# A change to a kernel

A Trainium2 kernel in Tile. Each change is traced through the code before it is run; then its result is given, and at the end why.

## The inputs

From the reference program:

~~~python
D_MODEL = 1024
BATCH = 1
SEQ = 1024
DEPTH = 1
CHUNK = 64
Q_BLOCK = 128
MIX = D_MODEL
W_LRU = MIX // 2
LRU_BLOCKS = 8
LRU_BW = W_LRU // LRU_BLOCKS
LRU_C = 8.0
CONV_A = 4
SB_HEADS = 4
SB_DH = MIX // 4 // SB_HEADS
SB_W = SB_HEADS * SB_DH
DF_HEADS = 4
DF_DV = MIX // 4 // DF_HEADS
DF_DQK = DF_DV // 2
DF_W = DF_HEADS * DF_DV
D_FF = ((8 * D_MODEL // 3 + 255) // 256) * 256
CONV_FF = 3
EPS = 1e-6
IN_SIZES = [W_LRU, W_LRU, SB_W, SB_W, SB_W, DF_W, DF_W, DF_W]
P_IN = sum(IN_SIZES)
kernel_name = 'hybrid_rglru_stickbreak_diffattn_convffn'
_drawn_inputs = setup_inputs
def setup_inputs(seed: int = 0) -> dict:
    key = jax.random.key(seed)
    ks = jax.random.split(key, 24)
    f32 = jnp.float32
    def nrm(k, shape, fan_in):
        return jax.random.normal(k, shape, f32) * (fan_in ** -0.5)
    def gain(k, shape):
        return 1.0 + 0.02 * jax.random.normal(k, shape, f32)
    def small(k, shape):
        return 0.01 * jax.random.normal(k, shape, f32)
    a_c = jax.random.uniform(ks[8], (DEPTH, W_LRU), f32, minval=0.9, maxval=0.999)
    a_base = a_c ** (1.0 / LRU_C)
    return {
        'x': jax.random.normal(ks[0], (BATCH, SEQ, D_MODEL), f32),
        'norm1_g': gain(ks[1], (DEPTH, D_MODEL)),
        'w_in': nrm(ks[2], (DEPTH, D_MODEL, P_IN), D_MODEL),
        'conv_a_w': nrm(ks[3], (DEPTH, CONV_A, W_LRU), CONV_A),
        'conv_a_b': small(ks[4], (DEPTH, W_LRU)),
        'w_rgate': nrm(ks[5], (DEPTH, LRU_BLOCKS, LRU_BW, LRU_BW), LRU_BW),
        'b_rgate': small(ks[6], (DEPTH, W_LRU)),
        'w_igate': nrm(ks[7], (DEPTH, LRU_BLOCKS, LRU_BW, LRU_BW), LRU_BW),
        'b_igate': small(ks[9], (DEPTH, W_LRU)),
        'lru_lambda': jnp.log(a_base) - jnp.log1p(-a_base),
        'lam_q1': 0.1 * jax.random.normal(ks[10], (DEPTH, DF_DQK), f32),
        'lam_k1': 0.1 * jax.random.normal(ks[11], (DEPTH, DF_DQK), f32),
        'lam_q2': 0.1 * jax.random.normal(ks[12], (DEPTH, DF_DQK), f32),
        'lam_k2': 0.1 * jax.random.normal(ks[13], (DEPTH, DF_DQK), f32),
        'subln_g': gain(ks[14], (DEPTH, DF_DV)),
        'w_out': nrm(ks[15], (DEPTH, MIX, D_MODEL), MIX),
        'norm2_g': gain(ks[16], (DEPTH, D_MODEL)),
        'w_ff_up': nrm(ks[17], (DEPTH, D_MODEL, 2 * D_FF), D_MODEL),
        'conv_ff_w': nrm(ks[18], (DEPTH, CONV_FF, 2 * D_FF), CONV_FF),
        'conv_ff_b': small(ks[19], (DEPTH, 2 * D_FF)),
        'w_ff_down': nrm(ks[20], (DEPTH, D_FF, D_MODEL), D_FF),
        'final_g': gain(ks[21], (D_MODEL,)),
    }
def setup_inputs(seed=0):
    import zlib
    import numpy as np
    out = dict(_drawn_inputs(seed))
    spreads = {}
    factors = {'norm1_g': 2.986,
     'b_rgate': 31.432,
     'b_igate': 30.299,
     'lam_q2': 200.0,
     'subln_g': 26.122,
     'norm2_g': 4.36,
     'conv_ff_b': 23.028,
     'final_g': 20.753,
     'conv_a_b': 3.01}
    for name, (base, spread) in spreads.items():
        noise = np.random.default_rng([zlib.crc32(name.encode()), seed]).standard_normal(out[name].shape)
        drawn = base * np.exp(spread * noise) if base else spread * noise
        out[name] = __import__('jax').numpy.asarray(drawn.astype(out[name].dtype))
    for name, factor in factors.items():
        out[name] = (out[name] * factor).astype(out[name].dtype)
    return out
~~~

## The kernel

This version passes the check below. Parts that the changes do not touch are left out, as marked.

~~~python
from contextlib import ExitStack
import concourse.bass as bass
import concourse.tile as tile
from concourse import bass_utils, mybir
from concourse.masks import make_identity
from concourse._compat import with_exitstack
F32 = mybir.dt.float32
F32R = mybir.dt.float32r
I32 = mybir.dt.int32
AF = mybir.ActivationFunctionType
ALU = mybir.AluOpType
PSUM = bass.MemoryType.PSUM
DRAM = bass.MemoryType.DRAM
P = 128
S = 1024
D = 1024
KT = D // P
HALF = 512
EPS = 1e-6
D_FF = 2816
NF = D_FF // P
LRU_C = 8.0
DF_SCALE = 32.0 ** -0.5
SB_SCALE = 64.0 ** -0.5
SLOPES = [2.0 ** (-2.0 * (h + 1)) for h in range(4)]
BIG = 1.0e30
LAM_INIT = 0.8 - 0.6 * 1.0
RSQRT_SEED = 0x5F3759DF
WARM = 14
WARM_T = 4
START = "n0 n1 t0 n2 t1 n3 t2 s1 t3 n4 s2 n5 t4 n6 t5 n7 s3 t6 t7".split()
VECTOR_HI = range(3, 23)
QUOTA = [5.0] * 32 + [4.0] * 16 + [4.8] * 10 + [0.0] * 6
CHORES = (1, 1, 2, 2, 2, 2, 2, 2)
P_COPY = "AAAAAAAA"
REST = (0, 1, 1, 1, 1, 9, 0, 0)
@with_exitstack
def hybrid_trunk(ctx: ExitStack, tc: tile.TileContext, x, norm1_g, w_in, conv_a_w, conv_a_b,
# ... lines 39 to 42 left out
    class Ordered:
        def __init__(self, engine):
            self.engine, self.before = engine, None
        def __getattr__(self, name):
            emit = getattr(self.engine, name)
            def call(*args, **kw):
                ins = emit(*args, **kw)
                if in_order[0]:
                    if self.before is not None:
                        tc.add_manual_dep(ins.ins, self.before.name,
                                          mybir.DependencyInfo(mybir.DependencyClass.NoSync,
                                                               mybir.DependencyReason.DATA),
                                          reason="written order")
                    self.before = ins.ins
                return ins
            return call
    V, A, T = Ordered(nc.vector), Ordered(nc.scalar), Ordered(nc.tensor)
    G = nc.gpsimd
    const = ctx.enter_context(tc.tile_pool(name="const", bufs=1))
    small = ctx.enter_context(tc.tile_pool(name="small", bufs=4))
    big = ctx.enter_context(tc.tile_pool(name="big", bufs=6))
    wst = ctx.enter_context(tc.tile_pool(name="wst", bufs=2))
    dram = ctx.enter_context(tc.tile_pool(name="dram", bufs=1, space=DRAM))
    ps2 = ctx.enter_context(tc.tile_pool(name="ps2", bufs=2, space=PSUM))
    bc = ExitStack()
    ps1 = bc.enter_context(tc.tile_pool(name="ps1", bufs=1, space=PSUM))
    table_use = [None]
    def act(*args, **kw):
        ins = A.activation(*args, **kw)
        if table_use[0] is not None:
            tc.add_manual_dep(ins.ins, table_use[0].name,
                              mybir.DependencyInfo(mybir.DependencyClass.NoSync, mybir.DependencyReason.DATA),
                              reason="table order")
        table_use[0] = ins.ins
    def b16(name, shape=(P, 8, HALF), dt=F32R):
        return big.tile(list(shape), dt, tag="b16", name=name)
    def two_banks(name):
        return ps2.tile([P, S], F32, tag="two", name=name)
    def bank_t(name):
        return ps1.tile([P, HALF], F32, tag="tp", name=name, bufs=3)
# ... lines 83 to 89 left out
    def add_cols(name, w2d, c0, dst=None):
        job_no[name] = len(jobs)
        jobs.append((name, w2d[:, c0:c0 + P].rearrange("(k p) c -> p k c", p=P), True, dst))
    def add_row(name, w2d, k, dst=None):
        job_no[name] = len(jobs)
        jobs.append((name, w2d[k * P:(k + 1) * P, :], False, dst))
    def load_to(n):
        while dma_done[0] < min(n, len(jobs)):
            name, src, cols, _ = jobs[dma_done[0]]
            shape = [P, 8, P] if cols else [P, D]
            if name in direct:
                raw = keep_dst["raw"](name)
            else:
                raw = wst.tile(shape, F32, tag="wraw", name=f"raw_{name}")
            nc.sync.dma_start(raw, src)
            raws[dma_done[0]] = raw
            dma_done[0] += 1
    def split_to(n):
        load_to(n)
        while split_done[0] < min(n, len(jobs)):
# ... lines 110 to 112 left out
            if dst is None:
                hi = wst.tile(shape, F32R, tag="whi", name=f"hi_{name}")
                lo = wst.tile(shape, F32R, tag="wlo", name=f"lo_{name}")
# ... lines 116 to 125 left out
    def weights(name):
        n = job_no[name]
        split_to(n + 1)
        load_to(n + 2)
        return parts.pop(name)
    def ahead(name, more=1):
        n = job_no[name]
        split_to(n + 1 + more)
        load_to(n + 3)
    FT = {}
# ... lines 136 to 143 left out
    def third():
        w = b16("third", (P, 2, 8, P))
        return w[:, 0], w[:, 1]
    for nm in first + later:
        add_cols(nm, w_in[0], FT[nm], third if nm == first[2] else None)
    STREAM = [6, 0, 1, 7, 4]
    KEEP = [2, 5, 3]
# ... lines 151 to 160 left out
    NH = NF // 2
    FO = [f for i in range(NH) for f in (i, i + NH)]
    ident = const.tile([P, P], F32, name="ident")
    make_identity(nc, ident)
    zero = const.tile([P, P], F32, name="zero")
    bones = const.tile([P, 2], F32, name="bones")
    pcol = const.tile([P, 32], F32, name="pcol")
    fcol = const.tile([P, 4 * 44], F32, name="fcol")
    gsub = const.tile([P, 1], F32, name="gsub")
    nlam = const.tile([P, 1], F32, name="nlam")
    spc = const.tile([P, 8], F32, name="spc")
    dfs = const.tile([P, 2], F32, name="dfs")
    eps = const.tile([P, 1], F32, name="eps")
    G.memset(eps, EPS)
    warm = const.tile([P, 1], F32, name="warm")
# ... lines 176 to 188 left out
    def rsqrt_start(xt, junk, scale):
        ss = small.tile([P, 1], F32, tag="ss", name="ss")
        A.activation(junk, xt, AF.Square, accum_out=ss)
        v = small.tile([P, 1], F32, tag="rv", name="rv")
        y = small.tile([P, 1], F32, tag="ry", name="ry")
        A.activation(y, ss, AF.Sqrt, scale=scale, bias=eps)
        V.tensor_scalar(v, ss, scale, EPS, ALU.mult, ALU.add)
        return v, y
    def rsqrt_end(v, y):
        q = small.tile([P, 1], F32, tag="rq", name="rq")
        V.reciprocal(y, y)
        V.scalar_tensor_tensor(q, y, y, v, ALU.mult, ALU.mult)
        V.tensor_scalar(q, q, -0.5, 1.5, ALU.mult, ALU.add)
        V.tensor_tensor(y, y, q, ALU.mult)
        return y
    def rsqrt_bits(ss, n, scale):
        v = small.tile([P, n], F32, tag="bv", name="bv", bufs=2)
        y = small.tile([P, n], F32, tag="by", name="by", bufs=2)
        q = small.tile([P, n], F32, tag="bq", name="bq", bufs=2)
# ... lines 208 to 216 left out
    def transpose_split(xg, hh, hl, t):
        q = (t % 4) * P
        for j in range(2):
            ps = bank_t(f"tp_{t}_{j}").rearrange("p (a b) -> p a b", a=4)
            for k in range(4):
                T.transpose(out=ps[:, k, :], in_=xg[:, (4 * j + k) * P:(4 * j + k + 1) * P], identity=ident)
            h = hh[:, 4 * j:4 * j + 4, q:q + P]
            A.copy(h, ps)
            V.tensor_tensor(hl[:, 4 * j:4 * j + 4, q:q + P], ps, h, ALU.subtract)
# ... lines 226 to 228 left out
    rec = rec_stack.enter_context(tc.tile_pool(name="rec", bufs=1))
    att = att_stack.enter_context(tc.tile_pool(name="att", bufs=1, side="right"))
    def at4(name):
        return att.tile([P, S + 8], F32, tag="at", name=name, bufs=7)
    def lr(name):
        return rec.tile([P, S + 8], F32, tag="lr", name=name, bufs=5)
    def c2(name, dt=F32R):
        return att.tile([P, HALF], dt, tag="c2", name=name, bufs=6)
    wm = ps1.tile([P, P], F32, tag="av", name="warm")
    for _ in range(WARM):
        T.matmul(wm[:, 0:P], lhsT=zero, rhs=zero, start=True, stop=True)
    gb1 = rec.tile([P, S], F32, tag="o", name="gb1", bufs=2)
    xts = []
    for t in range(8):
        if t < 4:
            xt = lr(f"x1_{t}")[:, 0:D]
        else:
            xt = att.tile([P, D], F32, tag="vt", name=f"x1_{t}", bufs=3) if t < 7 else at4(f"x1_{t}")[:, 0:D]
# ... lines 247 to 256 left out
    def mm3(ps, hi, lo, k, h, cs):
        T.matmul(ps, lhsT=hi[:, k, :], rhs=hTh[h][:, k, cs], start=(k == 0), stop=False)
        T.matmul(ps, lhsT=hi[:, k, :], rhs=hTl[h][:, k, cs], start=False, stop=False)
        T.matmul(ps, lhsT=lo[:, k, :], rhs=hTh[h][:, k, cs], start=False, stop=(k == KT - 1))
# ... lines 261 to 309 left out
    def setup_tab():
        tabi = at4("tabi")[:, 0:S].bitcast(I32)
        G.iota(tabi, pattern=[[-1, S]], base=896, channel_multiplier=1)
        V.tensor_copy(tab, tabi)
        V.scalar_tensor_tensor(tab, tab, -1.0, tab, ALU.mult, ALU.max)
        G.memset(tab[0:64, S - 64:S], BIG)
    qk = {}
    def keep_qk(key, scale):
        kind, slot, p = key[0], {"q": 0, "k": 2}[key[1]], int(key[2])
        def consume(h, ps):
            if (kind, p) not in qk:
                qk[kind, p] = b16(f"qk_{kind}{p}", (P, 4, S))
            cs = slice(h * HALF, (h + 1) * HALF)
            hi, lo = qk[kind, p][:, slot, cs], qk[kind, p][:, slot + 1, cs]
            if scale is None:
                A.copy(hi, ps)
                V.tensor_tensor(lo, ps, hi, ALU.subtract)
            else:
                A.activation(hi, ps, AF.Identity, scale=scale)
                V.scalar_tensor_tensor(lo, ps, scale, hi, ALU.mult, ALU.subtract)
        return consume
    vts = {}
    def values(key):
        def consume(h, ps):
            if h == 0:
                vts[key] = att.tile([P, 8, 2, 64], F32, tag="vt", name=f"v_{key}", bufs=3)
            sf = c2(f"vf_{key}_{h}", F32)
            A.copy(sf, ps)
            tp = bank_t(f"vp_{key}_{h}")
            for tb in range(4):
                T.transpose(out=tp[:, tb * P:(tb + 1) * P], in_=sf[:, tb * P:(tb + 1) * P], identity=ident)
            A.copy(vts[key][:, 4 * h:4 * h + 4, :, :], tp.rearrange("p (a b c) -> p a b c", a=4, b=2))
        return consume
# ... lines 343 to 345 left out
    def chore(n=1):
        for _ in range(n):
            if not chores:
                return
            if next(chores[0], "end") == "end":
                chores.pop(0)
# ... lines 352 to 367 left out
    def branch_y(c):
        def consume(h, ps):
            if h == 0:
                lru[c]["ya"] = lr(f"ya_{c}")
            A.copy(lru[c]["ya"][:, h * HALF:(h + 1) * HALF], ps)
            if h == 1:
                (chores if c < 3 else last_scan).append(recur_scan(c))
        return consume
    def recur_gates(c):
# ... lines 377 to 385 left out
        for nm in ("r", "i"):
            raw = st["w" + nm]
            gh = att.tile([P, P], F32R, tag="gw", name=f"gh{nm}_{c}", bufs=4)
            gl = att.tile([P, P], F32R, tag="gw", name=f"gl{nm}_{c}", bufs=4)
# ... lines 390 to 438 left out
    def store_mixed(kt, o, name, heads_apart=False):
        md = dram.tile([2, P, S], F32, name=f"m_{kt}")
# ... lines 441 to 466 left out
    def project(name):
        hi, lo = weights(name)
        for h in range(2):
            ps = bank_t(f"pj_{name}_{h}")
            for k in range(KT):
                mm3(ps, hi, lo, k, h, slice(0, HALF))
                if h == 0 and k == 5:
                    ahead(name)
                if k == KT - 1:
                    consumers[name](h, ps)
                yield
    def start_three(names, between):
        w = [parts.pop(nm) for nm in names]
        ps = [two_banks(f"pj_{nm}") for nm in names[:2]]
        for h in range(2):
            for i, nm in enumerate(names):
                bank = ps[i][:, h * HALF:(h + 1) * HALF] if i < 2 else bank_t(f"pj_{nm}_{h}")
                for k in range(KT):
                    mm3(bank, *w[i], k, h, slice(0, HALF))
                consumers[nm](h, bank)
                for fn in between.get((h, i), ()):
                    fn()
    done = set(first)
    def all_projections():
        for nm in later:
            yield from project(nm)
            done.add(nm)
    filler = all_projections()
    fed = [0]
    def fill_to(n):
        while fed[0] < n:
            fed[0] += 1
            next(filler, None)
    def need(*names):
        while not all(n in done for n in names):
            fed[0] += 1
            if next(filler, "end") == "end":
                return
# ... lines 505 to 522 left out
    def scores(kind, p, i, outs_, rows):
        W = P * (i + 1)
        t = qk[kind, p]
        for c0 in range(0, W, 512):
            n = max(256, min(512, W - c0))
            for m, (a, b) in enumerate(((0, 2), (0, 3), (1, 2))):
                for ps, r in outs_:
                    T.matmul(ps[:, c0:c0 + n], lhsT=t[r:r + rows, a, i * P:(i + 1) * P],
                             rhs=t[r:r + rows, b, c0:c0 + n], start=(m == 0), stop=(m == 2))
    sums = {}
    second = {}
    def part_a(kind, h, i, n):
        W = P * (i + 1)
        p, hh = h // 2, h % 2
        if kind == "d":
            mn = small.tile([P, 2], F32, tag="mn", name=f"mn_{h}_{i}")
            if (h % 2, i) == (0, 0):
                sums[h // 2] = small.tile([P, 16], F32, tag="s1", name=f"s1_{h // 2}", bufs=2)
            s1 = sums[h // 2][:, 8 * (h % 2) + i:8 * (h % 2) + i + 1]
            s2 = small.tile([P, 1], F32, tag="s2", name=f"s2_{h}_{i}")
            es = []
            pss = [two_banks(f"sd_{h}_{i}_{sub}") for sub in range(2)]
            scores(kind, p, i, [(ps, 64 * hh + 32 * sub) for sub, ps in enumerate(pss)], 32)
            for sub, ps in enumerate(pss):
                e = at4(f"e_{h}_{i}_{sub}")
                V.tensor_tensor_reduce(e[:, 0:W], ps[:, 0:W], tab[:, S - W:S], SLOPES[h], 3.0 * BIG,
# ... lines 549 to 571 left out
        held[n] = (gam, bet)
        yield
    def part_b(kind, h, i, held):
        W = P * (i + 1)
# ... lines 576 to 586 left out
    def weighted(ptiles, vt, hh, j, put, name, nh):
        av = ps1.tile([P, P], F32, tag="av", name=f"av_{name}")
        held = []
        def gather(c, pt):
            for b in (2, 3, 0, 1):
                kb, qi = 1 - b // 2, b % 2
                if c == j and b == 0:
                    continue
                T.matmul(av[64 * qi:64 * qi + 64, :], lhsT=vt[:, 2 * c + kb, hh, :], rhs=pt[:, b * P:(b + 1) * P],
                         start=(c == 0 and kb == 0), stop=(c == j and kb == qi))
# ... lines 597 to 617 left out
    def put_split(o, hh, j):
        def put(av):
            A.copy(o[:, 512 * hh + P * j:512 * hh + P * j + P], av)
        return put
    def put_plain(o, hh, j):
        def put(av):
            for qi in range(2):
                c0 = P * (2 * j + qi)
                (V.tensor_copy if (hh, j) == (1, 2) else A.copy)(o[64 * hh:64 * hh + 64, c0:c0 + P], av[64 * qi:64 * qi + 64, :])
        return put
    def sub_norm(p, o):
# ... lines 629 to 638 left out
        m2 = small.tile([P, 16], F32, tag="m2", name=f"m2_{p}", bufs=2)
# ... lines 640 to 659 left out
    tiles = [("d", h, i) for h in range(4) for i in range(8)]
# ... lines 661 to 665 left out
    def load_mixed():
        for g in range(4):
            mixed[g] = b16(f"mx{g}", (P, 8, 2, 256))
        for g in range(4):
            for kt in STREAM + KEEP[:-2]:
                if kt in mix_dram:
                    load_mixed_tile(g, kt)
                elif g == 0:
                    late.append(kt)
    def load_mixed_tile(g, kt):
        cs = slice(g * 256, (g + 1) * 256)
        nc.sync.dma_start(mixed[g][:, kt].bitcast(F32), mix_dram[kt][:, :, cs].rearrange("a p s -> p a s"))
# ... lines 678 to 692 left out
    held = {}
# ... lines 694 to 696 left out
    def drain(gen):
        for _ in gen:
            pass
    def tile_a(n):
        if n >= len(tiles):
            return
        kind, h, i = tiles[n]
        yield from part_a(kind, h, i, n)
    quota = 0.0
    drain(tile_a(0))
    for n, (kind, h, i) in enumerate(tiles):
# ... lines 708 to 738 left out
        for at, pc_ in enumerate(sched):
# ... lines 740 to 746 left out
        if i % 2 == 1:
# ... lines 748 to 751 left out
            if outs[kind, p] is None:
                outs[kind, p] = rec.tile([P, S], F32, tag="o", name=f"o_{kind}{p}", bufs=2)
# ... lines 754 to 767 left out
    ff = ctx.enter_context(tc.tile_pool(name="ff", bufs=1, side="right"))
    def x4(name, shape=(P, 8, P), dt=F32R):
        return ff.tile(list(shape), dt, tag="x4", name=name, bufs=6)
    def sc(name, shape=(P, 8, P), dt=F32):
        return ff.tile(list(shape), dt, tag="sc", name=name, bufs=2)
    def cv_t(name):
        return ff.tile([P, S], F32, tag="cv", name=name, bufs=2)
    def w2_t(i, name, shape=(P, D), dt=F32):
        return ff.tile(list(shape), dt, tag=f"w2{i}", name=name)
    def snap(tag, name, n=HALF):
        return ff.tile([P, n], F32, tag=tag, name=name)
# ... lines 779 to 784 left out
    def load_ff():
        nc.sync.dma_start(gb2, norm2_g.broadcast_to([P, D]))
        nc.sync.dma_start(frows[0], cfw[0:88])
        nc.sync.dma_start(frows[1][0:44], cfw[88:132])
        nc.sync.dma_start(frows[1][44:88], cfb)
    def setup_ff():
        for j in range(2):
            pf = bank_t(f"pf{j}")
            T.transpose(out=pf[:, 0:88], in_=frows[j], identity=ident[0:88, 0:88])
            V.tensor_copy(fcol[:, 88 * j:88 * j + 88], pf[:, 0:88])
    x2_dram = dram.tile([4, P, D], F32, name="x2_dram")
    qdram = [dram.tile([7, 2, P, HALF], F32, name=f"qd_{i}") for i in range((NH + 1) // 2)]
    hns = {}
    B = {}
    started = {}
    def norm2_add(t, ps):
        V.tensor_tensor(acc[t], acc[t], ps, ALU.add)
        ss = small.tile([P, 1], F32, tag="ss", name="ss")
        y = small.tile([P, 1], F32, tag="ry", name="ry")
        A.activation(ps, acc[t], AF.Square, accum_out=ss)
        A.activation(y, ss, AF.Sqrt, scale=1.0 / D, bias=eps)
        started[t] = (ss, y)
    def norm2_r(t):
        ss, y = started[t]
        v = small.tile([P, 1], F32, tag="rv", name="rv")
        V.tensor_scalar(v, ss, 1.0 / D, EPS, ALU.mult, ALU.add)
        started[t] = rsqrt_end(v, y)
    def norm2_x(t):
        hns[t] = cv_t(f"xg2_{t}")
        V.scalar_tensor_tensor(hns[t], acc[t], started.pop(t), gb2, ALU.mult, ALU.mult)
    def norm2_a(t, ps):
        V.tensor_tensor(acc[t], acc[t], ps, ALU.add)
        started[t] = rsqrt_start(acc[t], ps, 1.0 / D)
    def norm2_b(t):
        r = rsqrt_end(*started.pop(t))
        xg = cv_t(f"xg2_{t}")
        V.scalar_tensor_tensor(xg, acc[t], r, gb2, ALU.mult, ALU.mult)
        hns[t] = xg
        if t < 4:
            nc.sync.dma_start(x2_dram[t], acc[t])
    def norm2(t, ps):
        norm2_a(t, ps)
        norm2_b(t)
    def quarter(name):
        return b16(name, (P, 2, 4, HALF))
    def norm2_t(t):
        if t == 0:
            B["h"], B["l"] = b16("h2h"), b16("h2l")
        transpose_split(hns.pop(t), B["h"], B["l"], t)
    def banks_of(t):
        xg = hns.pop(t)
        res = []
        for j in range(2):
            ps = bank_t(f"tp_{t}_{j}").rearrange("p (a b) -> p a b", a=4)
            for k in range(4):
                T.transpose(out=ps[:, k, :], in_=xg[:, (4 * j + k) * P:(4 * j + k + 1) * P], identity=ident)
            res.append(ps)
        return res
    t12, t3f = {}, {}
    def sub(o, a, b):
        V.tensor_tensor(o, a, b, ALU.subtract)
    def tq(t):
        return slice((t % 4) * P, (t % 4 + 1) * P)
    def halves4(tile_):
        return tile_[:, 0], tile_[:, 1]
    def t12_tiles(t):
        if t == 4:
            B["T1"], B["22"], B["T2"] = quarter("T1"), quarter("B22"), quarter("T2")
            B["T4"] = fin.tile([P, 2, 4, HALF], F32R, tag="acc03", name="T4")
        if t == 5:
            t12[t] = (t12[4][0], snap("sb", "t2f_5").rearrange("p (a b) -> p a b", a=4))
        else:
            t12[t] = halves4(x4(f"t12_{t}", (P, 2, 4, P), F32) if t == 7 else sc(f"t12_{t}", (P, 2, 4, P)))
        if t % 2 == 0:
            t3f[t], t3f[t + 1] = halves4(sc(f"t3f_{t}", (P, 2, 4, P)) if t == 4
                                         else x4(f"t3f_{t}", (P, 2, 4, P), F32))
    def t3_b22(t, c22):
        q, b22 = tq(t), B["22"]
        sub(t3f[t], c22, t3f[t])
        sub(b22[:, 1, :, q], c22, b22[:, 0, :, q])
    def last_tokens(t):
        t12_tiles(t)
        q = tq(t)
        t1f, t2f = t12[t]
        b22, t1, t2 = B["22"], B["T1"], B["T2"]
        ps0, ps1 = banks_of(t)
        sub(t1f, ps0, B["h"][:, 0:4, q])
        A.copy(t3f[t], ps0)
        sub(t1f, t1f, B["l"][:, 0:4, q])
        A.copy(b22[:, 0, :, q], ps1)
        sub(t2f, ps1, t1f)
        A.copy(t1[:, 0, :, q], t1f)
        A.copy(t2[:, 0, :, q], t2f)
        t3_b22(t, ps1)
        sub(t1[:, 1, :, q], t1f, t1[:, 0, :, q])
        sub(t2[:, 1, :, q], t2f, t2[:, 0, :, q])
    c22s = {}
    def last_t1(t):
        t12_tiles(t)
        q, t1 = tq(t), B["T1"]
        ps0, ps1 = banks_of(t)
        if t == 6:
            c22s[6], c22s[7] = halves4(x4("c22", (P, 2, 4, P), F32))
        sub(t12[t][0], ps0, B["h"][:, 0:4, q])
        sub(t12[t][0], t12[t][0], B["l"][:, 0:4, q])
        A.copy(t1[:, 0, :, q], t12[t][0])
        A.copy(t3f[t], ps0)
        A.copy(c22s[t], ps1)
    def last_t1_low(t):
        sub(B["T1"][:, 1, :, tq(t)], t12[t][0], B["T1"][:, 0, :, tq(t)])
    def last_t2(ts_):
        for t in ts_:
            sub(t12[t][1], c22s[t], t12[t][0])
            A.copy(B["T2"][:, 0, :, tq(t)], t12[t][1])
        for t in ts_:
            sub(B["T2"][:, 1, :, tq(t)], t12[t][1], B["T2"][:, 0, :, tq(t)])
    def last_b22(t):
        A.copy(B["22"][:, 0, :, tq(t)], c22s[t])
        t3_b22(t, c22s[t])
    def t3_parts(t):
        if t == 4:
            B["T3"] = quarter("T3")
        q, t3 = tq(t), B["T3"]
        A.copy(t3[:, 0, :, q], t3f[t])
        sub(t3[:, 1, :, q], t3f[t], t3[:, 0, :, q])
    def t4_sum(t, eng):
        q, f = tq(t), t12[t][1]
        eng.tensor_tensor(f, f, B["h"][:, 4:8, q], ALU.subtract)
        eng.tensor_tensor(f, f, B["l"][:, 4:8, q], ALU.subtract)
    def t4_parts(t, eng):
        q, t4, f = tq(t), B["T4"], t12[t][1]
        A.copy(t4[:, 0, :, q], f)
        eng.tensor_tensor(t4[:, 1, :, q], f, t4[:, 0, :, q], ALU.subtract)
    rg, rv, wx, wy, wz, ww = {}, {}, {}, {}, {}, {}
    def load_cols(n, which, tile_):
        c0 = (FO[n] + (NF if which == "v" else 0)) * P
        nc.sync.dma_start(tile_, w_ff_up[0, :, c0:c0 + P].rearrange("(k p) c -> p k c", p=P))
        (rv if which == "v" else rg)[n] = tile_
    def raw_t(name):
        return wst.tile([P, 8, P], F32, tag="wraw", name=name)
    def load_pair(n):
        if n < NF:
            load_cols(n, "g", raw_t(f"rg_{n}"))
            load_cols(n, "v", sc(f"rv_{n}"))
    def split(hi, lo, raw):
        A.copy(hi, raw)
        sub(lo, raw, hi)
    def prep_x(n, part="hl"):
        if "h" in part:
            if n < 2:
                hi = wst.tile([P, 8, P], F32R, tag="whi", name=f"xh_{n}")
                lo = wst.tile([P, 8, P], F32R, tag="wlo", name=f"xl_{n}")
            else:
                hi, lo = x4(f"xh_{n}"), x4(f"xl_{n}")
            wx[n] = (hi, lo)
            A.copy(hi, rg[n])
        if "l" in part:
            sub(wx[n][1], rg[n], wx[n][0])
    def prep_w(n, part="hl"):
        if "h" in part:
            w = w2_t((n + 1) % 2, f"w_{n}", (P, 2, 4, P), F32R)
            ww[n] = (w[:, 0], w[:, 1])
            A.copy(w[:, 0], rv[n][:, 4:8])
        if "l" in part:
            sub(ww[n][1], rv[n][:, 4:8], ww[n][0])
    def prep_s(n, part="yz"):
        g, v = rg[n], rv[n]
        if "y" in part:
            V.tensor_tensor(v[:, 4:8], v[:, 0:4], v[:, 4:8], ALU.add)
            sub(v[:, 0:4], g[:, 0:4], v[:, 0:4])
        if "z" in part:
            sub(g[:, 0:4], v[:, 4:8], g[:, 0:4])
            sub(g[:, 4:8], g[:, 4:8], g[:, 0:4])
    def prep_yz(name, n):
        hi, lo = x4(f"{name}h_{n}"), x4(f"{name}l_{n}")
        one, two = (rv[n][:, 4:8], rg[n][:, 0:4]) if name == "y" else (rv[n][:, 0:4], rg[n][:, 4:8])
        A.copy(hi[:, 0:4], one)
        A.copy(hi[:, 4:8], two)
        sub(lo[:, 0:4], one, hi[:, 0:4])
        sub(lo[:, 4:8], two, hi[:, 4:8])
        (wy if name == "y" else wz)[n] = (hi, lo)
    def product(ps, w, k0, b, begin, skip=False, ks=range(4)):
        hi, lo = w
        bh, bl = b
        for k in ks:
            T.matmul(ps, lhsT=hi[:, k0 + k, :], rhs=bh(k), start=(begin and k == 0), stop=False,
                     skip_group_check=skip)
            T.matmul(ps, lhsT=hi[:, k0 + k, :], rhs=bl(k), start=False, stop=False, skip_group_check=skip)
            T.matmul(ps, lhsT=lo[:, k0 + k, :], rhs=bh(k), start=False, stop=(k == 3), skip_group_check=skip)
    def b_(name):
        if name in ("11", "21"):
            k0 = 0 if name == "11" else 4
            return (lambda k: B["h"][:, k0 + k, :]), (lambda k: B["l"][:, k0 + k, :])
        return (lambda k: B[name][:, 0, k, :]), (lambda k: B[name][:, 1, k, :])
    H0, H1 = slice(0, HALF), slice(HALF, S)
    ad, be, p1, u2, cg, cvl, ga, va = {}, {}, {}, {}, {}, {}, {}, {}
    def prod1(n, ks=range(4)):
        if n not in ad:
            ad[n] = two_banks(f"ad_{n}")
        product(ad[n][:, H0], wx[n], 0, b_("11"), True, ks=ks)
    def copy1(n):
        A.copy(ad[n][:, H1], ad[n][:, H0])
    def prod2(n):
        product(ad[n][:, H1], wx.pop(n), 4, b_("21"), False, True)
    def c11(n):
        cg[n] = wst.tile([P, S], F32, tag="whi", name=f"cg_{n}")
        A.copy(cg[n][:, H0], ad.pop(n)[:, H1])
    def tap0(name, c, f):
        cv = cv_t(name)
        A.activation(cv, c, AF.Identity, bias=ffb(f), scale=ffw(2, f))
        return cv
    def taps(cv, c, f):
        for k in (1, 0):
            d = 2 - k
            V.scalar_tensor_tensor(cv[:, d:], c[:, 0:S - d], ffw(k, f), cv[:, d:], ALU.mult, ALU.add)
    def gate_tap0(n):
        if n >= 0:
            ga[n] = tap0(f"ga_{n}", cg[n], FO[n])
    def gate_taps(n):
        if n >= 0:
            taps(ga[n], cg.pop(n), FO[n])
    def val_taps(n):
        if n >= 0:
            taps(va[n], cvl.pop(n), NF + FO[n])
    def silu(n):
        if n >= 0:
            A.activation(ga[n], ga[n], AF.Silu)
    gt = {}
    QN = ("11", "S1", "S2", "S4", "S3", "12", "22")
    def quart(name, i, n=1):
        if n == 1:
            return qdram[i // 2][QN.index(name), i % 2]
        return qdram[i // 2][QN.index(name)].rearrange("f p s -> p f s")
    def s3_sum(i):
        if i >= 0:
            g0 = gt[2 * i]
            sub(g0[:, H1], g0[:, H0], g0[:, H1])
            nc.sync.dma_start(quart("S3", i), g0[:, H1])
    def s_sums(i):
        if i >= 0:
            g0, g1 = gt.pop(2 * i), gt.pop(2 * i + 1)
            sub(g1[:, H1], g1[:, H1], g0[:, H1])
            nc.sync.dma_start(quart("S2", i), g1[:, H1])
            V.tensor_tensor(g0[:, H0], g0[:, H0], g1[:, H1], ALU.add)
            nc.sync.dma_start(quart("S1", i), g0[:, H0])
            sub(g1[:, H0], g1[:, H0], g1[:, H1])
            nc.sync.dma_start(quart("S4", i), g1[:, H0])
    def gated(n):
        if n >= 0:
            i = n // 2
            g = wst.tile([P, S], F32, tag="wlo" if n % 2 else "whi", name=f"g_{n}")
            V.tensor_tensor(g, va.pop(n), ga.pop(n), ALU.mult)
            gt[n] = g
            if n % 2 == 0:
                nc.sync.dma_start(quart("11", i), g[:, H0])
            else:
                nc.sync.dma_start(quart("12", i), g[:, H0])
                nc.sync.dma_start(quart("22", i), g[:, H1])
    def bank_s(i, name):
        return psd.tile([P, HALF], F32, tag=f"s{(i + 3) % 4}", name=name, bufs=1)
    u3, pb, pe = {}, {}, {}
    def prod5(n):
        pb[n] = bank_s(2 * n, f"b_{n}")
        product(pb[n], wy[n], 0, b_("T1"), True)
    def prod6(n):
        product(ad[n][:, H0], wy.pop(n), 4, b_("T2"), False, True)
    def prod4(n):
        pe[n] = bank_s(2 * n + 1, f"e_{n}")
        product(pe[n], ww.pop(n), 0, b_("T4"), True)
    def prod7(n):
        product(ad[n][:, H0], wz[n], 0, b_("T3"), False, True)
    def prod3(n):
        product(pb[n], wz[n], 4, b_("22"), False, True)
        if n < NF - 1:
            wz.pop(n)
    def copy2(n):
        u2[n] = snap("sb", f"u2_{n}")
        A.copy(u2[n], ad[n][:, H0])
    def copy3(n):
        u3[n] = snap("sa", f"u3_{n}")
        A.copy(u3[n], ad[n][:, H0])
    def c22_c21(n, beside=lambda: None, behind=lambda: None):
        cvl[n] = wst.tile([P, S], F32, tag="wlo", name=f"cv_{n}")
        va[n] = cv_t(f"va_{n}")
        V.tensor_tensor(cvl[n][:, H1], u3[n], u5 if n == NF - 1 else pb[n], ALU.add)
        beside()
        V.tensor_tensor(cvl[n][:, H0], u3.pop(n), pe.pop(n), ALU.subtract)
        for h in (H1, H0):
            A.activation(va[n][:, h], cvl[n][:, h], AF.Identity, bias=ffb(NF + FO[n]), scale=ffw(2, NF + FO[n]))
        behind()
    def c12(n):
        V.tensor_tensor(cg[n][:, H1], u2.pop(n), pb[n], ALU.add)
    u5 = None
    def frame(n, nxt):
        nonlocal u5
        if n >= 2:
            prod1(n)
        c11(n - 1)
        if n > 0:
            c22_c21(n - 1, lambda: prep_w(n + 1, "h") if 0 < n < NF - 1 else None,
                    lambda: prep_w(n + 1, "l") if 0 < n < NF - 1 else None)
            if n % 2 == 0:
                s3_sum(n // 2 - 1)
            val_taps(n - 1)
        if n >= 2:
            copy1(n)
        if n == 1:
            prod5(n)
        if n > 0:
            prod3(n - 1)
            c12(n - 1)
            prep_yz("z", n)
        load_pair(n + 2)
        if n > 0:
            gate_tap0(n - 1)
        if n >= 2:
            prod2(n)
        nxt(0)
        if n > 0:
            gate_taps(n - 1)
        if n != 1:
            prod5(n)
        nxt(1)
        if n % 2 == 1:
            s_sums((n - 3) // 2)
        if n == NF - 1:
            u5 = x4("u5", (P, HALF), F32)
            A.copy(u5, pb[n])
        prod6(n)
        copy2(n)
        if n > 0:
            silu(n - 1)
        nxt(2)
        if n == NF - 1:
            prod3(n)
        prod4(n)
        if n > 0:
            gated(n - 1)
        nxt(3)
        prod7(n)
        copy3(n)
    def operands(n):
        def step(i):
            if i == 0:
                if n >= 2:
                    prep_x(n, "h")
                if n < 2:
                    prep_w(n, "h")
            elif i == 1:
                if n >= 2:
                    prep_x(n, "l")
                if n < 2:
                    prep_w(n, "l")
                prep_s(n)
            else:
                prep_yz("y", n)
        return step
    def out_mm(ps, t, kt, hi, lo, begin, end):
        m = mixed[t // 2][:, kt]
        tsl = slice((t % 2) * P, (t % 2 + 1) * P)
        for n in range(2):
            ns = slice(n * HALF, (n + 1) * HALF)
            T.matmul(ps[:, ns], lhsT=m[:, 0, tsl], rhs=hi[:, ns], start=begin, stop=False)
            T.matmul(ps[:, ns], lhsT=m[:, 0, tsl], rhs=lo[:, ns], start=False, stop=False)
            T.matmul(ps[:, ns], lhsT=m[:, 1, tsl], rhs=hi[:, ns], start=False, stop=end)
    NS = len(STREAM)
    for grp in range(4):
        toks = (2 * grp, 2 * grp + 1)
        pss = {t: two_banks(f"oc_{t}") for t in toks}
        for ki, kt in enumerate(STREAM + (KEEP if grp == 0 else [])):
            nm = f"wo{grp}_{kt}"
            hi, lo = weights(nm)
            ahead(nm)
            if kt in KEEP:
                kept[kt] = (hi, lo)
            for t in toks:
                out_mm(pss[t], t, kt, hi, lo, ki == 0, ki == 7)
            if grp == 0:
                chore(REST[ki])
                if ki == 7:
                    rec_stack.close()
                    fin = ctx.enter_context(tc.tile_pool(name="fin", bufs=1))
                    acc03 = fin.tile([P, 4, D], F32, tag="acc03", name="acc03")
                    acc += [acc03[:, t, :] for t in range(4)]
                    acc += [fin.tile([P, D], F32, name=f"acc_{t}") for t in range(4, 8)]
            if ki == (7 if grp == 0 else 1):
                for t in toks:
                    nc.sync.dma_start(acc[t], x[0, t * P:(t + 1) * P, :])
                if grp == 0:
                    load_ff()
            if ki == 2 and grp == 1:
                setup_ff()
            if ki == 3 and grp in (1, 2):
                for t in (2 * grp - 2, 2 * grp - 1):
                    norm2_t(t)
            if grp == 3:
                if ki == 1:
                    in_order[0] = True
                    load_cols(1, "g", w2_t(1, "rg_1a"))
                if ki == 2:
                    load_cols(0, "g", raw_t("rg_0"))
                    load_cols(0, "v", raw_t("rv_0"))
                    ahead(f"wo3_{STREAM[3]}", 0)
                    last_tokens(4)
                if ki == 3:
                    ahead(f"wo3_{STREAM[4]}", 0)
                    t4_sum(4, V)
                    last_tokens(5)
                if ki == 4:
                    t4_parts(4, V)
                    prep_x(1)
                    prep_x(0)
                    t4_sum(5, V)
                    t4_parts(5, V)
        if grp == 0:
            for t in toks:
                norm2(t, pss[t])
            continue
        for t in toks:
            for i, kt in enumerate(KEEP):
                out_mm(pss[t], t, kt, *kept[kt], False, i == len(KEEP) - 1)
            if grp == 3 and t == 6:
                prep_w(0)
                norm2_add(t, pss[t])
                prep_s(0, "y")
                norm2_r(t)
            elif grp == 3:
                norm2_add(t, pss[t])
            else:
                norm2(t, pss[t])
    norm2_x(6)
    prod1(0)
    prep_s(0, "z")
    norm2_r(7)
    norm2_x(7)
    copy1(0)
    last_t1(6)
    prod1(1)
    last_t1_low(6)
    prep_yz("y", 0)
    prod2(0)
    copy1(1)
    last_t1(7)
    last_t1_low(7)
    load_pair(1)
    load_pair(2)
    bc.close()
    psd = ctx.enter_context(tc.tile_pool(name="psd", bufs=1, space=PSUM))
    for i in range(4):
        psd.tile([P, HALF], F32, tag=f"s{i}", name=f"s{i}", bufs=1)
    prod5(0)
    last_t2((6, 7))
    prod6(0)
    copy2(0)
    for t in (6, 7):
        t4_sum(t, V)
    for t in (6, 7):
        t4_parts(t, V)
    prod4(0)
    for t in (6, 7):
        last_b22(t)
    prep_yz("z", 0)
    for t in range(4, 8):
        t3_parts(t)
    prod2(1)
    prep_w(1)
    prep_s(1)
    prod7(0)
    copy3(0)
    prep_yz("y", 1)
    for n in range(1, NF - 1):
        frame(n, operands(n + 1))
    dw = {}
    PRODS = (("11", "a"), ("S1", "b"), ("S2", "b"), ("S4", "c"), ("S3", "a"), ("12", "d"), ("22", "d"))
    STEPS = [(k, j) for k in range(7) for j in range(6)]
    def dw_at(which, j):
        f = 2 * j + (0 if which in "ab" else 12)
        if f // 4 not in dw:
            dw[f // 4] = b16(f"dw_{f // 4}", (P, 4, D), F32)
        cols = H0 if which in "ad" else H1
        return dw[f // 4][:, f % 4:f % 4 + (1 if j == 5 else 2), cols]
    def load_b(which, j):
        r0 = (2 * j + (0 if which in "ab" else NH)) * P
        n = 1 if j == 5 else 2
        nc.sync.dma_start(dw_at(which, j), w_ff_down[0, r0:r0 + n * P, H0 if which in "ad" else H1]
                          .rearrange("(f p) s -> p f s", p=P))
    LOAD_B = [("a", j) for j in range(6)] + [("b", j) for j in range(6)] + [("c", j) for j in range(6)]
    LOAD_B += [("d", j) for j in range(6)]
    b_done = [0]
    a_done = [0]
    araw = {}
    A_TAGS = ["wraw", "wraw"]
    def load_b_to(n):
        while b_done[0] < min(n, len(LOAD_B)):
            load_b(*LOAD_B[b_done[0]])
            b_done[0] += 1
    def load_a_to(n):
        while a_done[0] < min(n, len(STEPS)):
            s_ = a_done[0]
            k, j = STEPS[s_]
            tag = A_TAGS[s_] if s_ < len(A_TAGS) else ("wlo", "whi")[s_ % 2]
            if j == 5:
                araw[s_] = wst.tile([P, 1, HALF], F32, tag=tag, name=f"ar_{s_}")
                nc.sync.dma_start(araw[s_][:, 0], quart(PRODS[k][0], 2 * j))
            else:
                sh = (P, 2, HALF)
                araw[s_] = w2_t(1, "ar_3", sh) if s_ == 3 else wst.tile(list(sh), F32, tag=tag, name=f"ar_{s_}")
                nc.sync.dma_start(araw[s_], quart(PRODS[k][0], 2 * j, 2))
            a_done[0] += 1
    aops, bops = {}, {}
    def b_tiles(s_):
        sh = (P, 2, HALF)
        if s_ == 0:
            return sc("bh_0", sh, F32R), w2_t(1, "bl_0", sh, F32R)
        if s_ == 1:
            return sc("bh_1", sh, F32R), w2_t(0, "bl_1", sh, F32R)
        turn = (s_ - s_ // 6 - 2) % 3
        if turn == 1:
            return sc(f"bh_{s_}", sh, F32R), sc(f"bl_{s_}", sh, F32R)
        pool, tag = (wst, "wraw") if turn == 0 else (ff, "cv")
        return tuple(pool.tile(list(sh), F32R, tag=tag, name=f"b{c}_{s_}", bufs=2) for c in "hl")
    def prep(s_, part="ab"):
        if s_ >= len(STEPS):
            return
        k, j = STEPS[s_]
        which = PRODS[k][1]
        if "b" in part:
            q = dw_at(which, j)
            if k == 1:
                sub(q, q, dw_at("a", j))
            elif k == 2:
                sub(q, dw_at("c", j), q)
            elif k == 4:
                sub(q, dw_at("b", j), q)
        if "a" in part:
            load_a_to(s_ + 1)
            raw = araw.pop(s_)
            if j == 5:
                both = w2_t(1, f"a_{s_}", (P, 2, HALF), F32R)
                hi, lo = both[:, 0:1], both[:, 1:2]
            else:
                hi, lo = x4(f"ah_{s_}", (P, 2, HALF)), x4(f"al_{s_}", (P, 2, HALF))
            split(hi, lo, raw)
            aops[s_] = (hi, lo)
        if "b" in part:
            raw = dw_at(which, j)
            if j == 5:
                hi, lo = (ff.tile([P, 1, HALF], F32R, tag=tag, name=f"b_{s_}{tag}") for tag in ("sa", "sb"))
            else:
                hi, lo = b_tiles(s_)
            split(hi, lo, raw)
            if k == 5:
                sub(raw, dw_at("b", j), raw)
            bops[s_] = (hi, lo)
    pu = {}
    pv = []
    def bank_of(k, t):
        if k in (1, 3, 5):
            if not pv:
                pv.extend((two_banks("v_0"), two_banks("v_1")))
            return pv[t // 2][:, (t % 2) * HALF:(t % 2 + 1) * HALF]
        if t not in pu:
            pu[t] = psd.tile([P, HALF], F32, tag=f"s{(3, 0, 1, 2)[t]}", name=f"u_{t}", bufs=1)
        return pu[t]
    def down_mm(s_, t):
        k, j = STEPS[s_]
        (ah, al), (bh, bl) = aops[s_], bops[s_]
        ts_ = slice(t * P, (t + 1) * P)
        ps = bank_of(k, t)
        fresh = k in (0, 1, 5, 6)
        nf = 1 if j == 5 else 2
        for q in range(nf):
            end = j == 5 and q == nf - 1
            T.matmul(ps, lhsT=ah[:, q, ts_], rhs=bh[:, q, :], start=(fresh and j == 0 and q == 0), stop=False,
                     skip_group_check=not fresh)
            T.matmul(ps, lhsT=ah[:, q, ts_], rhs=bl[:, q, :], start=False, stop=False, skip_group_check=not fresh)
            T.matmul(ps, lhsT=al[:, q, ts_], rhs=bh[:, q, :], start=False, stop=end, skip_group_check=not fresh)
    def step_mm(s_):
        for t in range(4):
            down_mm(s_, t)
    def add_to(t, cs, ps, op=ALU.add):
        V.tensor_tensor(acc[t][:, cs], acc[t][:, cs], ps, op)
    GOES = ([(0, H0)], [(4, H1)], [(0, H1)], [(0, H1)], [(4, H0), (4, H1)], [(0, H0)])
    todo = []
    def flush(k):
        for t in range(4):
            for t0, cs in GOES[k]:
                todo.append(lambda t=t, t0=t0, cs=cs: add_to(t0 + t, cs, bank_of(k, t)))
            if k in (3, 4):
                todo.append(lambda t=t: right_half(GOES[k][0][0] + t))
            if k == 5:
                todo.append(lambda t=t: left_a(t))
                if t > 0:
                    todo.append(lambda t=t: left_b(t - 1))
        if k == 5:
            todo.append(lambda: left_b(3))
    def o_view(t):
        i = 12 + 2 * t if t < 4 else 2 * (t - 4)
        return dw[i // 4][:, i % 4:i % 4 + 2, H1 if t < 4 else H0]
    ssr, left = {}, {}
    def right_half(t):
        ssr[t] = small.tile([P, 1], F32, tag="sr", name=f"sr_{t}", bufs=8)
        o = o_view(t)[:, 1]
        A.activation(o, acc[t][:, H1], AF.Square, accum_out=ssr[t])
        V.tensor_scalar(ssr[t], ssr[t], 1.0 / D, EPS, ALU.mult, ALU.add)
        V.tensor_tensor(o, acc[t][:, H1], gfin[:, H1], ALU.mult)
    def left_a(t):
        sl = small.tile([P, 1], F32, tag="sl", name=f"sl_{t}")
        v = small.tile([P, 1], F32, tag="rv", name="rv")
        y = small.tile([P, 1], F32, tag="ry", name="ry")
        A.activation(o_view(t)[:, 0], acc[t][:, H0], AF.Square, accum_out=sl)
        A.activation(y, sl, AF.Sqrt, scale=1.0 / D, bias=ssr[t])
        left[t] = (sl, v, y)
    def left_b(t):
        o = o_view(t)
        sl, v, y = left.pop(t)
        V.tensor_scalar(v, sl, 1.0 / D, ssr[t], ALU.mult, ALU.add)
        r = rsqrt_end(v, y)
        A.activation(o[:, 1], o[:, 1], AF.Identity, scale=r)
        V.scalar_tensor_tensor(o[:, 0], acc[t][:, H0], r, gfin[:, H0], ALU.mult, ALU.mult)
        nc.sync.dma_start(out[0, t * P:(t + 1) * P, H1], o[:, 1])
        nc.sync.dma_start(out[0, t * P:(t + 1) * P, H0], o[:, 0])
    def final_left(t):
        add_to(t, H0, bank_of(6, t - 4), ALU.subtract)
        left_a(t)
        left_b(t)
    last = NF - 1
    def start_down(i):
        if i == 0:
            load_a_to(1)
            load_b_to(1)
            load_a_to(2)
            load_b_to(4)
        elif i == 2:
            prep(0, "a")
        elif i == 3:
            prep(0, "b")
            prep(1, "a")
    frame(last, start_down)
    acc03 = fin.tile([P, 4, D], F32, tag="acc03", name="acc03b")
    for t in range(4):
        acc[t] = acc03[:, t, :]
    load_a_to(3)
    load_b_to(6)
    c11(last)
    c22_c21(last)
    c12(last)
    prep(1, "b")
    step_mm(0)
    gate_tap0(last)
    prep(2)
    val_taps(last)
    step_mm(1)
    gate_taps(last)
    for t in range(4):
        nc.sync.dma_start(acc[t], x2_dram[t])
    prep(3)
    silu(last)
# ... lines 1443 to 1468 left out
_INS = ['x', 'norm1_g', 'w_in', 'conv_a_w', 'conv_a_b', 'w_rgate', 'b_rgate', 'w_igate', 'b_igate',
        'lru_lambda', 'lam_q1', 'lam_k1', 'lam_q2', 'lam_k2', 'subln_g', 'w_out', 'norm2_g',
        'w_ff_up', 'conv_ff_w', 'conv_ff_b', 'w_ff_down', 'final_g']
_OUTS = [((1, 1024, 1024), 'float32')]
def kernel(**inputs):
# ... lines 1474 to 1480 left out
    for name in _INS:
        a = _np.ascontiguousarray(inputs[name])
        arrays[f"in_{name}_dram"] = a
        args.append(nc.dram_tensor(f"in_{name}_dram", a.shape, _mybir.dt.from_np(a.dtype), kind="ExternalInput").ap())
    for i, (shape, dtype) in enumerate(_OUTS):
        dt = _mybir.dt.from_np(_np.dtype(dtype))
        args.append(nc.dram_tensor(f"out_{i}_dram", shape, dt, kind="ExternalOutput").ap())
# ... lines 1488 to 1492 left out
~~~

## The check

Each version is built for the chip and then run in the instruction-level simulator with its race detector on. The run must end, and the outputs must be finite and agree with the reference within bounds. A version can fail by a data race, a semaphore race, a deadlock, NaN or inf, wrong values, a read of memory that it has not written, or a refusal by the build. The simulator fills memory that was never written with NaN and refuses most reads of bytes that still belong to an earlier tile. Tile gives a tile its slot at its first write; tiles of one tag take their slots in the order in which the code first writes them, while other ready work may be reordered; a deadlock over slots is found when the kernel is built.

## Change 1, to the kernel above

~~~diff
--- before.py
+++ after.py
@@ -1191,11 +1191,8 @@
                     t4_sum(4, V)
                     last_tokens(5)
                 if ki == 4:
+                    prep_x(0)
                     t4_parts(4, V)
-                    prep_x(1)
-                    prep_x(0)
-                    t4_sum(5, V)
-                    t4_parts(5, V)
         if grp == 0:
             for t in toks:
                 norm2(t, pss[t])
@@ -1204,8 +1201,8 @@
             for i, kt in enumerate(KEEP):
                 out_mm(pss[t], t, kt, *kept[kt], False, i == len(KEEP) - 1)
             if grp == 3 and t == 6:
+                norm2_add(t, pss[t])
                 prep_w(0)
-                norm2_add(t, pss[t])
                 prep_s(0, "y")
                 norm2_r(t)
             elif grp == 3:
@@ -1214,13 +1211,14 @@
                 norm2(t, pss[t])
     norm2_x(6)
     prod1(0)
-    prep_s(0, "z")
+    prep_x(1)
     norm2_r(7)
     norm2_x(7)
     copy1(0)
     last_t1(6)
     prod1(1)
     last_t1_low(6)
+    prep_s(0, "z")
     prep_yz("y", 0)
     prod2(0)
     copy1(1)
@@ -1234,12 +1232,12 @@
         psd.tile([P, HALF], F32, tag=f"s{i}", name=f"s{i}", bufs=1)
     prod5(0)
     last_t2((6, 7))
+    for t in (5, 6, 7):
+        t4_sum(t, V)
+    for t in (5, 6, 7):
+        t4_parts(t, V)
     prod6(0)
     copy2(0)
-    for t in (6, 7):
-        t4_sum(t, V)
-    for t in (6, 7):
-        t4_parts(t, V)
     prod4(0)
     for t in (6, 7):
         last_b22(t)
~~~

### Trace

1. The hunks, in order.
 - Group 3, `ki == 4`: `prep_x(0)` moves ahead of `t4_parts(4, V)`. `prep_x(1)`, `t4_sum(5, V)` and `t4_parts(5, V)` leave. Touches tags `whi`, `wlo`, `rg_0`, `rg_1a`, T4 and `t2f_5`.
 - Group 3, `t == 6`: `norm2_add` now precedes `prep_w(0)`. Touches `acc[6]`, its PSUM pair and tag `w21`.
 - After `prod1(0)`: `prep_x(1)` replaces `prep_s(0, "z")`, which goes behind `last_t1_low(6)`.
 - After `prod5(0)`: `t4_sum` and `t4_parts` for 5, 6, 7 go between `last_t2` and `prod6(0)`. Touches `t2f_5` (tag `sb`), T4, `sc`.

2. First hunk, `whi`/`wlo`. `prep_x` for n < 2 takes `wst.tile(... tag="whi")` and `tag="wlo"`, two slots each. The old first-write order was xh_1, xh_0; it is now xh_0, xh_1. The previous holders are the pairs of wo3_7 and wo3_4, whose readers are `out_mm` at `ki` 3 and 4, all written before. `cg_0` takes its slot only in `c11(0)` inside `frame(1)`, behind `prod1` and `prod2`. That is sound.

3. Is `rg_0` still raw when `prep_x(0)` reads it? Its first rewrite is `sub(g[:, 0:4], v[:, 4:8], g[:, 0:4])` in `prep_s(0, "z")`, now even later. Likewise `prep_w(0)` reads `rv[0][:, 4:8]` before `prep_s(0, "y")` rewrites it. Both readings precede the rewrites.

4. Second hunk. `norm2_add(6)` reads and writes `pss[6]` after the last `out_mm`; swapping it with the weight split shares no bytes between them. What of the slot for `w_0`? `prep_w(0)` allocates `w2_t((n + 1) % 2, ...)`; with n = 0 the index is 1, so the tag is `f"w2{i}"` = `w21`. The pool is `tc.tile_pool(name="ff", bufs=1, side="right")` and `w2_t` passes no `bufs`, so `w21` has one slot.

5. Who holds `w21` then? At `ki == 1` of group 3, `load_cols(1, "g", w2_t(1, "rg_1a"))` writes tile `rg_1a` by DMA, index 1 again: `w21`. `rg[1]` names it until `load_pair(1)`, written far below. Its readers are both in `prep_x(1)`: `A.copy(hi, rg[n])` and `sub(wx[n][1], rg[n], wx[n][0])`, which is `V.tensor_tensor`. In the old text these stand at `ki == 4`, ahead of `prep_w(0)`. In the new text they stand after `prod1(0)`, behind `prep_w(0)`.

6. Could the scheduler simply run `prep_x(1)` first? `in_order[0] = True` is set at `ki == 1` of group 3, before any of this. `Ordered` then adds for each call `tc.add_manual_dep(ins.ins, self.before.name, ...)`, so every A instruction depends on the A instruction written before it, and V likewise. `prep_w(0)` begins with `A.copy(w[:, 0], rv[n][:, 4:8])`, the first write of `w_0`. The A copy of `prep_x(1)` is chained behind that through the activations of `norm2_add(7)`.

7. The circle: the first write of `w_0` needs the only `w21` slot, held by `rg_1a`. That slot is freed when all accessors of `rg_1a` are done, including both in `prep_x(1)`. The A copy of `prep_x(1)` needs the written-order edge from the A copy of `w_0`. The V subtraction also reads `xh_1`, which that A copy writes. No step of this circle can start.

8. Could the left-out lines free it? Lines 779-784 may allocate other tiles of `w2` tags, but a single `w21` slot still has to pass from `rg_1a` to `w_0`, in that written order. Nothing printed gives `w21` a second slot.

9. Third hunk otherwise: `prod1(1)` follows `prep_x(1)`, and `prep_yz("y", 0)`, which reads `rg[n][:, 0:4]`, follows the moved `prep_s(0, "z")`. The names are written before they are read.

10. Fourth hunk: is `t2f_5` overwritten in `sb`? `copy2(0)` takes `snap("sb", "u2_0")`, and `t4_sum(5)` and `t4_parts(5)` are now ahead of it, so that slot is released in time. `t12_6` takes a `sc` slot after `last_tokens(5)` and `t4_parts(4)`, which hold the last uses of `t12_4`. `prod4(0)` reads T4 after all four quarters are written. `last_t2` writes `t12[6][1]` and `t12[7][1]` before `t4_sum` alters them. This hunk is consistent.

11. The one fault is the ring over the `w21` slot. It does not depend on timing, since every edge is fixed by written order or by the single slot. It is met when the slots are given out, at the build, before any value is computed. The forecast is a deadlock found by the build.

Verdict before the run: it deadlocks (chance of passing: 3 in 100).

### Result

The version deadlocked.

~~~text
DeadlockException: Deadlock detected!
Tile rg_1_5194 (needed by I-5195, InstDMACopy from kernel.py::921) is waiting for a slot of tag 'wraw' of pool 'wst' (bufs=2); all of that tag's slots are held by rg_0_4948, rv_0_4950.
Tile acc03b_8421 (needed by I-8506, InstDMACopy from kernel.py::1438) is waiting for a slot of tag 'acc03' of pool 'fin' (bufs=1); all of that tag's slots are held by T4_4955.
Tile w_0_5060 (needed by I-5061, InstTensorCopy from kernel.py::49) is waiting for a slot of tag 'w21' of pool 'ff' (bufs=1); all of that tag's slots are held by rg_1a_4928.
If the tiles on a line above must be live at the same time, raise bufs= for their tag or give some of them another tag.
  line 1486, in kernel: with _tile.TileContext(nc) as tc:
~~~

## Trying a fix

Steps 5 to 7 found this fault: the message's w_0_5060, needed by I-5061, is the first write in `prep_w(0)`, and rg_1a_4928 holds the one `w21` slot. `prep_w(0)` must follow `prep_x(1)`, yet precede `prep_s(0, "y")`, so both move.

~~~diff
--- before.py
+++ after.py
@@ -1203,6 +1203,4 @@
             if grp == 3 and t == 6:
                 norm2_add(t, pss[t])
-                prep_w(0)
-                prep_s(0, "y")
                 norm2_r(t)
             elif grp == 3:
@@ -1213,4 +1211,6 @@
     prod1(0)
     prep_x(1)
+    prep_w(0)
+    prep_s(0, "y")
     norm2_r(7)
     norm2_x(7)
~~~

Both readers of `rg_1a` now precede the first write of `w_0`, so `w21` can pass on. `prep_w(0)` still reads `rv[0][:, 4:8]` before `prep_s(0, "y")` rewrites it, and both stand before `prep_s(0, "z")`, `prep_yz("y", 0)` and `prod4(0)`. No tile is added. The waits on `wraw` and `acc03` should clear downstream. A second hidden ring is the remaining risk, but the recounted `sc`, `sb` and PSUM orders show none. Chance of passing: 92 in 100.

The patched version passed the check.

The run confirms the cause: the build finishes and the outputs agree; it was not run on a chip. The patch cures the fault for the check. It gives up the place of `prep_w(0)` and `prep_s(0, "y")` between `norm2_add(6)` and `norm2_r(6)`; both now stand behind `norm2_add(7)`. Writing `prep_x(1)` just ahead of `prep_w(0)` in the `t == 6` branch was another place to mend, untried.

## Why change 1 failed

A slot passes to the next tile that takes it only when every access of its holder is done, so no such access may be ordered behind that tile's first write. The message shows the wait and the holder; the release after the last access is Tile's own rule; the order comes from `Ordered` with `in_order[0] = True`.

Before the change, `prep_x(1)` at `ki == 4`, ahead of `prep_w(0)`, protected these lines. The other two waits in the message went with the same patch.

On a chip. The build stops while the instructions are being ordered, so no program exists and nothing reaches a chip.

The trace in hindsight. The forecast was right, and steps 5 to 7 decided it. The message settles the doubt in step 8, since it gives the slot count of the tag.

The patched version keeps the moves of `prep_x(1)`, `prep_s(0, "z")` and the `t4_sum` and `t4_parts` calls for 5, 6 and 7, and it passes. That bears out steps 9 and 10 for these moves taken together. No second fault showed behind the first.

To carry over. When a read is moved later in code whose engine order is pinned as written, find the tag and slot count of the tile it reads. Check that the read does not wait, through the written order of any engine or through data, for the first write of the tile that needs that slot next.
